# Reworked end of the kernel: final-norm gain applied block by block during the last down projection, row scaling split over two engines, output stored in halves

A Trainium2 kernel in raw Bass, reviewed for correctness before it was run.

## The reference

~~~python
import math
import jax, jax.numpy as jnp
from jax import lax
import numpy as np
D_MODEL = 2048
BATCH = 1
SEQ = 256
DEPTH = 2
CHUNK = 64
NORM_EPS = 1e-6
MLSTM_HEADS = 4
MLSTM_DQK = 128
MLSTM_DV = 256
GATE_SOFTCAP = 15.0
RET_HEADS = 4
RET_DK = 256
RET_DV = 256
ROPE_BASE = 10000.0
GDN_QK_HEADS = 16
GDN_V_HEADS = 32
GDN_DK = 128
GDN_DV = 128
CONV_WIDTH = 4
D_FF = -(-8 * D_MODEL // (3 * 256)) * 256
MLSTM_QK_W = MLSTM_HEADS * MLSTM_DQK
MLSTM_V_W = MLSTM_HEADS * MLSTM_DV
RET_QK_W = RET_HEADS * RET_DK
RET_V_W = RET_HEADS * RET_DV
L0_SPLITS = [MLSTM_QK_W, MLSTM_QK_W, MLSTM_V_W, MLSTM_V_W, 2 * MLSTM_HEADS,
             RET_QK_W, RET_QK_W, RET_V_W, RET_V_W]
L0_IN_W = sum(L0_SPLITS)
L0_MIX_W = MLSTM_V_W + RET_V_W
GDN_QK_W = GDN_QK_HEADS * GDN_DK
GDN_V_W = GDN_V_HEADS * GDN_DV
GDN_CONV_C = 2 * GDN_QK_W + GDN_V_W
L1_SPLITS = [GDN_CONV_C, GDN_V_W, GDN_V_HEADS, GDN_V_HEADS]
L1_IN_W = sum(L1_SPLITS)
kernel_name = 'hybrid_mlstm_retention_gdn_trunk'
def _rmsnorm(x, w):
    xf = x.astype(jnp.float32)
    y = xf * lax.rsqrt(jnp.mean(xf * xf, axis=-1, keepdims=True) + NORM_EPS)
    return (y * w.astype(jnp.float32)).astype(x.dtype)
def _head_rmsnorm(t):
    return t * lax.rsqrt(jnp.mean(t * t, axis=-1, keepdims=True) + NORM_EPS)
def _l2norm(t):
    return t * lax.rsqrt(jnp.sum(t * t, axis=-1, keepdims=True) + NORM_EPS)
def _split(h, sizes):
    return jnp.split(h, [int(c) for c in np.cumsum(sizes)[:-1]], axis=-1)
def _to_chunks(t):
    b, s, h, d = t.shape
    return t.reshape(b, s // CHUNK, CHUNK, h, d).transpose(0, 3, 1, 2, 4)
def _from_chunks(t):
    b, h, n, l, d = t.shape
    return t.transpose(0, 2, 3, 1, 4).reshape(b, n * l, h, d)
def _gate_chunks(t):
    b, s, h = t.shape
    return t.reshape(b, s // CHUNK, CHUNK, h).transpose(0, 3, 1, 2)
def _causal_mask(strict=False):
    return jnp.tril(jnp.ones((CHUNK, CHUNK), dtype=bool), -1 if strict else 0)
def _chunk_major(t):
    return jnp.moveaxis(t, 2, 0)
def _rotary(t, positions):
    d = t.shape[-1]
    inv_freq = ROPE_BASE ** (-jnp.arange(0, d, 2, dtype=jnp.float32) / d)
    ang = positions.astype(jnp.float32)[..., None] * inv_freq
    cos = jnp.cos(ang)[:, :, None, :]
    sin = jnp.sin(ang)[:, :, None, :]
    t1, t2 = t[..., 0::2], t[..., 1::2]
    return jnp.stack([t1 * cos - t2 * sin, t1 * sin + t2 * cos], axis=-1).reshape(t.shape)
def _mlstm_chunkwise(q, k, v, log_i, log_f):
    causal = _causal_mask()
    b_cum = jnp.cumsum(log_f, axis=-1)
    g = b_cum[..., -1]
    log_d = jnp.where(causal, b_cum[..., :, None] - b_cum[..., None, :] + log_i[..., None, :], -jnp.inf)
    m_intra = jnp.max(log_d, axis=-1)
    log_w = g[..., None] - b_cum + log_i
    m_w = jnp.max(log_w, axis=-1)
    bsz, nh, _, _, dk = q.shape
    dv = v.shape[-1]
    def step(carry, xs):
        c_mat, n_vec, m_run = carry
        q_c, k_c, v_c, lw_c, mw_c, g_c = xs
        qc_out = jnp.einsum('bhld,bhde->bhle', q_c, c_mat)
        qn_out = jnp.einsum('bhld,bhd->bhl', q_c, n_vec)
        m_new = jnp.maximum(g_c + m_run, mw_c)
        decay = jnp.exp(g_c + m_run - m_new)
        kw = k_c * jnp.exp(lw_c - m_new[..., None])[..., None]
        c_mat = decay[..., None, None] * c_mat + jnp.einsum('bhld,bhle->bhde', kw, v_c)
        n_vec = decay[..., None] * n_vec + jnp.sum(kw, axis=-2)
        return (c_mat, n_vec, m_new), (qc_out, qn_out, m_run)
    init = (jnp.zeros((bsz, nh, dk, dv), jnp.float32),
            jnp.zeros((bsz, nh, dk), jnp.float32),
            jnp.full((bsz, nh), -jnp.inf, dtype=jnp.float32))
    _, (qc, qn, m_prev) = lax.scan(
        step, init,
        (_chunk_major(q), _chunk_major(k), _chunk_major(v), _chunk_major(log_w), _chunk_major(m_w), _chunk_major(g)))
    qc = jnp.moveaxis(qc, 0, 2)
    qn = jnp.moveaxis(qn, 0, 2)
    m_prev = jnp.moveaxis(m_prev, 0, 2)
    m_inter = b_cum + m_prev[..., None]
    m_t = jnp.maximum(m_inter, m_intra)
    inter_scale = jnp.exp(m_inter - m_t)
    s = jnp.einsum('bhnld,bhnsd->bhnls', q, k) * jnp.exp(log_d - m_t[..., None])
    num = jnp.einsum('bhnls,bhnse->bhnle', s, v) + inter_scale[..., None] * qc
    den = jnp.sum(s, axis=-1) + inter_scale * qn
    return num / jnp.maximum(jnp.abs(den), jnp.exp(-m_t))[..., None]
def _retention_chunkwise(q, k, v, log_gamma):
    causal = _causal_mask()
    pos = jnp.arange(CHUNK, dtype=jnp.float32)
    rel = jnp.where(causal, pos[:, None] - pos[None, :], 0.0)
    d_intra = jnp.where(causal, jnp.exp(rel * log_gamma[:, None, None]), 0.0)
    scores = jnp.einsum('bhnld,bhnsd->bhnls', q, k) * d_intra[:, None]
    intra = jnp.einsum('bhnls,bhnse->bhnle', scores, v)
    lg = log_gamma[:, None]
    k_w = k * jnp.exp((CHUNK - 1 - pos) * lg)[:, None, :, None]
    q_w = q * jnp.exp((pos + 1) * lg)[:, None, :, None]
    chunk_decay = jnp.exp(CHUNK * log_gamma)[None, :, None, None]
    def step(r, xs):
        qw_c, kw_c, v_c = xs
        out = jnp.einsum('bhld,bhde->bhle', qw_c, r)
        r = chunk_decay * r + jnp.einsum('bhld,bhle->bhde', kw_c, v_c)
        return r, out
    bsz, nh, _, _, dk = q.shape
    init = jnp.zeros((bsz, nh, dk, v.shape[-1]), jnp.float32)
    _, inter = lax.scan(step, init, (_chunk_major(q_w), _chunk_major(k_w), _chunk_major(v)))
    return intra + jnp.moveaxis(inter, 0, 2)
def _gated_delta_chunkwise(q, k, v, log_alpha, beta):
    causal = _causal_mask()
    strict = _causal_mask(strict=True)
    g_cum = jnp.cumsum(log_alpha, axis=-1)
    decay = jnp.exp(jnp.where(causal, g_cum[..., :, None] - g_cum[..., None, :], -jnp.inf))
    k_beta = k * beta[..., None]
    a = jnp.where(strict, jnp.einsum('bhnld,bhnsd->bhnls', k_beta, k) * decay, 0.0)
    dv = v.shape[-1]
    rhs = jnp.concatenate([v * beta[..., None], k_beta * jnp.exp(g_cum)[..., None]], axis=-1)
    sol = lax.linalg.triangular_solve(a, rhs, left_side=True, lower=True, unit_diagonal=True)
    u, w = sol[..., :dv], sol[..., dv:]
    attn = jnp.where(causal, jnp.einsum('bhnld,bhnsd->bhnls', q, k) * decay, 0.0)
    q_g = q * jnp.exp(g_cum)[..., None]
    k_tail = k * jnp.exp(g_cum[..., -1:] - g_cum)[..., None]
    g_tot = jnp.exp(g_cum[..., -1])
    def step(s, xs):
        qg_c, w_c, u_c, attn_c, kt_c, gt_c = xs
        v_new = u_c - jnp.einsum('bhld,bhde->bhle', w_c, s)
        out = jnp.einsum('bhld,bhde->bhle', qg_c, s) + jnp.einsum('bhls,bhse->bhle', attn_c, v_new)
        s = gt_c[..., None, None] * s + jnp.einsum('bhld,bhle->bhde', kt_c, v_new)
        return s, out
    bsz, nh, _, _, dk = q.shape
    init = jnp.zeros((bsz, nh, dk, dv), jnp.float32)
    _, out = lax.scan(step, init, (_chunk_major(q_g), _chunk_major(w), _chunk_major(u),
                                   _chunk_major(attn), _chunk_major(k_tail), _chunk_major(g_tot)))
    return jnp.moveaxis(out, 0, 2)
def _causal_depthwise_conv(x, w):
    return lax.conv_general_dilated(
        x, w[:, None, :].astype(x.dtype), window_strides=(1,), padding=[(CONV_WIDTH - 1, 0)],
        dimension_numbers=('NWC', 'WIO', 'NWC'), feature_group_count=x.shape[-1])
def _mlstm_retention_mixer(h, positions, w_in, gate_bias, mlstm_norm, w_out):
    bsz, s, _ = h.shape
    f32 = jnp.float32
    proj = h @ w_in
    q_m, k_m, v_m, o_m, if_m, q_r, k_r, v_r, g_r = _split(proj, L0_SPLITS)
    q_m = q_m.reshape(bsz, s, MLSTM_HEADS, MLSTM_DQK).astype(f32) * (MLSTM_DQK ** -0.5)
    k_m = k_m.reshape(bsz, s, MLSTM_HEADS, MLSTM_DQK).astype(f32)
    v_m = v_m.reshape(bsz, s, MLSTM_HEADS, MLSTM_DV).astype(f32)
    gates = if_m.astype(f32) + gate_bias.astype(f32)
    gates = GATE_SOFTCAP * jnp.tanh(gates / GATE_SOFTCAP)
    log_i = gates[..., :MLSTM_HEADS]
    log_f = jax.nn.log_sigmoid(gates[..., MLSTM_HEADS:])
    h_m = _from_chunks(_mlstm_chunkwise(_to_chunks(q_m), _to_chunks(k_m), _to_chunks(v_m),
                                        _gate_chunks(log_i), _gate_chunks(log_f)))
    h_m = _head_rmsnorm(h_m) * mlstm_norm.astype(f32).reshape(MLSTM_HEADS, MLSTM_DV)
    h_m = jax.nn.sigmoid(o_m.astype(f32)) * h_m.reshape(bsz, s, MLSTM_V_W)
    q_r = _rotary(q_r.reshape(bsz, s, RET_HEADS, RET_DK).astype(f32), positions)
    k_r = _rotary(k_r.reshape(bsz, s, RET_HEADS, RET_DK).astype(f32), positions) * (RET_DK ** -0.5)
    v_r = v_r.reshape(bsz, s, RET_HEADS, RET_DV).astype(f32)
    log_gamma = jnp.log(1.0 - 2.0 ** (-5.0 - jnp.arange(RET_HEADS, dtype=f32)))
    y_r = _from_chunks(_retention_chunkwise(_to_chunks(q_r), _to_chunks(k_r), _to_chunks(v_r), log_gamma))
    y_r = _head_rmsnorm(y_r).reshape(bsz, s, RET_V_W) * jax.nn.silu(g_r.astype(f32))
    mixed = jnp.concatenate([h_m, y_r], axis=-1).astype(h.dtype)
    return mixed @ w_out
def _gated_deltanet_mixer(h, w_in, conv_w, a_log, dt_bias, norm_w, w_out):
    bsz, s, _ = h.shape
    f32 = jnp.float32
    proj = h @ w_in
    qkv, z, b_pre, a_pre = _split(proj, L1_SPLITS)
    qkv = jax.nn.silu(_causal_depthwise_conv(qkv, conv_w))
    q, k, v = _split(qkv, [GDN_QK_W, GDN_QK_W, GDN_V_W])
    rep = GDN_V_HEADS // GDN_QK_HEADS
    q = jnp.repeat(_l2norm(q.reshape(bsz, s, GDN_QK_HEADS, GDN_DK).astype(f32)), rep, axis=2) * (GDN_DK ** -0.5)
    k = jnp.repeat(_l2norm(k.reshape(bsz, s, GDN_QK_HEADS, GDN_DK).astype(f32)), rep, axis=2)
    v = v.reshape(bsz, s, GDN_V_HEADS, GDN_DV).astype(f32)
    beta = jax.nn.sigmoid(b_pre.astype(f32))
    log_alpha = -jnp.exp(a_log.astype(f32)) * jax.nn.softplus(a_pre.astype(f32) + dt_bias.astype(f32))
    o = _from_chunks(_gated_delta_chunkwise(_to_chunks(q), _to_chunks(k), _to_chunks(v),
                                            _gate_chunks(log_alpha), _gate_chunks(beta)))
    o = _head_rmsnorm(o) * norm_w.astype(f32)
    o = o.reshape(bsz, s, GDN_V_W) * jax.nn.silu(z.astype(f32))
    return o.astype(h.dtype) @ w_out
def _swiglu(h, w_gate, w_up, w_down):
    return (jax.nn.silu(h @ w_gate) * (h @ w_up)) @ w_down
def setup_inputs(seed: int = 0) -> dict:
    key = jax.random.key(seed)
    ks = jax.random.split(key, 32)
    f32 = jnp.float32
    def dense(k, fan_in, fan_out):
        return jax.random.normal(k, (fan_in, fan_out), f32) * (fan_in ** -0.5)
    def gain(k, n):
        return 1.0 + 0.02 * jax.random.normal(k, (n,), f32)
    x = jax.random.normal(ks[0], (BATCH, SEQ, D_MODEL), f32)
    positions = jnp.broadcast_to(jnp.arange(SEQ, dtype=jnp.int32)[None, :], (BATCH, SEQ))
    i_bias = 0.1 * jax.random.normal(ks[1], (MLSTM_HEADS,), f32)
    f_bias = jnp.linspace(3.0, 6.0, MLSTM_HEADS, dtype=f32) + 0.1 * jax.random.normal(ks[2], (MLSTM_HEADS,), f32)
    dt = jnp.exp(jax.random.uniform(ks[3], (GDN_V_HEADS,), f32, minval=math.log(1e-3), maxval=math.log(1e-1)))
    return {
        'x': x,
        'positions': positions,
        'l0_norm_mix': gain(ks[4], D_MODEL),
        'l0_w_in': dense(ks[5], D_MODEL, L0_IN_W),
        'l0_gate_bias': jnp.concatenate([i_bias, f_bias]),
        'l0_mlstm_norm': gain(ks[6], MLSTM_V_W),
        'l0_w_out': dense(ks[7], L0_MIX_W, D_MODEL),
        'l0_norm_ffn': gain(ks[8], D_MODEL),
        'l0_w_gate': dense(ks[9], D_MODEL, D_FF),
        'l0_w_up': dense(ks[10], D_MODEL, D_FF),
        'l0_w_down': dense(ks[11], D_FF, D_MODEL),
        'l1_norm_mix': gain(ks[12], D_MODEL),
        'l1_w_in': dense(ks[13], D_MODEL, L1_IN_W),
        'l1_conv_w': jax.random.normal(ks[14], (CONV_WIDTH, GDN_CONV_C), f32) * (CONV_WIDTH ** -0.5),
        'l1_a_log': jnp.log(jax.random.uniform(ks[15], (GDN_V_HEADS,), f32, minval=1.0, maxval=16.0)),
        'l1_dt_bias': dt + jnp.log(-jnp.expm1(-dt)),
        'l1_gdn_norm': gain(ks[16], GDN_DV),
        'l1_w_out': dense(ks[17], GDN_V_W, D_MODEL),
        'l1_norm_ffn': gain(ks[18], D_MODEL),
        'l1_w_gate': dense(ks[19], D_MODEL, D_FF),
        'l1_w_up': dense(ks[20], D_MODEL, D_FF),
        'l1_w_down': dense(ks[21], D_FF, D_MODEL),
        'final_norm': gain(ks[22], D_MODEL),
    }
def reference(x, positions, l0_norm_mix, l0_w_in, l0_gate_bias, l0_mlstm_norm, l0_w_out,
              l0_norm_ffn, l0_w_gate, l0_w_up, l0_w_down,
              l1_norm_mix, l1_w_in, l1_conv_w, l1_a_log, l1_dt_bias, l1_gdn_norm, l1_w_out,
              l1_norm_ffn, l1_w_gate, l1_w_up, l1_w_down, final_norm):
    norm_mix = [l0_norm_mix, l1_norm_mix]
    norm_ffn = [l0_norm_ffn, l1_norm_ffn]
    ffn = [(l0_w_gate, l0_w_up, l0_w_down), (l1_w_gate, l1_w_up, l1_w_down)]
    for layer in range(DEPTH):
        h = _rmsnorm(x, norm_mix[layer])
        if layer % 2 == 0:
            x = x + _mlstm_retention_mixer(h, positions, l0_w_in, l0_gate_bias, l0_mlstm_norm, l0_w_out)
        else:
            x = x + _gated_deltanet_mixer(h, l1_w_in, l1_conv_w, l1_a_log, l1_dt_bias, l1_gdn_norm, l1_w_out)
        h = _rmsnorm(x, norm_ffn[layer])
        x = x + _swiglu(h, *ffn[layer])
    return _rmsnorm(x, final_norm)
_drawn_inputs = setup_inputs
def setup_inputs(seed=0):
    import zlib
    import numpy as np
    out = dict(_drawn_inputs(seed))
    spreads = {}
    factors = {'l0_mlstm_norm': 6.029,
     'l0_norm_ffn': 3.506,
     'l1_norm_mix': 3.893,
     'l1_gdn_norm': 6.219,
     'l1_norm_ffn': 14.561,
     'final_norm': 8.017}
    for name, (base, spread) in spreads.items():
        noise = np.random.default_rng([zlib.crc32(name.encode()), seed]).standard_normal(out[name].shape)
        drawn = base * np.exp(spread * noise) if base else spread * noise
        out[name] = __import__('jax').numpy.asarray(drawn.astype(out[name].dtype))
    for name, factor in factors.items():
        out[name] = (out[name] * factor).astype(out[name].dtype)
    return out
~~~

## The kernel before

This version passed the check below.

Parts that the change does not touch are left out, as marked.

~~~python
from contextlib import ExitStack
import numpy as np
import concourse.bass as bass
from concourse import mybir
F32 = mybir.dt.float32
F32R = mybir.dt.float32r
I32 = mybir.dt.int32
ALU = mybir.AluOpType
ACT = mybir.ActivationFunctionType
AX = mybir.AxisListType
P = 128
SEQ, D = 256, 2048
M = SEQ // P
KT = D // P
FF = -(-8 * D // (3 * 256)) * 256
FKT = FF // P
NB = 512
EPS = 1e-6
SLOTS = 4
MH, MDQK, MDV = 4, 128, 256
RH, RD = 4, 256
QKH, VH, GD = 16, 32, 128
CW = 4
ROUNDS = 4
LEAF = 32
HQ, HV = QKH // ROUNDS, VH // ROUNDS
SOFTCAP = 15.0
NEG = -1e30
TWO_PI = [6.28125, np.floor((2 * np.pi - 6.28125) * 2 ** 20) / 2 ** 20]
TWO_PI = [float(v) for v in TWO_PI + [2 * np.pi - sum(TWO_PI)]]
PI_BELOW = 3.1415925
# ... lines 32 to 35 left out
GW = (8, 64)
HALF = P // 2
CONST_PARTS = [("ident", 128), ("upto", 128), ("after", 128), ("ones", 128), ("neg", 384),
               ("low_up", 256), ("decay", RH * 256), ("freq", 128),
               ("leaf_eye", LEAF * LEAF // 2)]
CONST_AT = {}
# ... lines 42 to 45 left out
CONST_W = _n
# ... lines 47 to 71 left out
PHASES = [("l0a", KT // 2, 4), ("l0b", KT // 2, 2), ("l0c", KT // 2, 8), ("out0", KT // 2, 4), ("gu0", KT // 2, 2 * FF // NB),
# ... lines 73 to 80 left out
UNIT_END, BLOCK_END = _u, _b
MLSTM_HEAD = ["rows", "d_psum", "d_max", "d_exp", "s_psum", "s_prod", "st_psum", "st_copy", "num_psum", "num_div"]
# ... lines 83 to 91 left out
AHEAD = 2
L0_SLOTS = ([0, 3, 5, 7, 9, 16, 17, 33, 35, 37, 39, 41, 43, 45, 47]
            + [49, 50, 51, 53, 54, 55, 56, 57, 59, 60, 61, 62, 64, 65, 66, 67, 71, 73, 75, 76, 77])
GATES_AT = 6
O_SLOTS = [183, 186, 189]
Z_BLOCK = 16
Z_GATED = [146, 149, 164, 167, 173, 181, 189]
GDN_GATE_STEPS = ["raw", "exp", "log1p", "sums", "sums_exp", "neg"]
GATE_AT = {s: i + 1 for i, s in enumerate(GDN_GATE_STEPS)}
ROUND_AT = [20, 57, 94, 131]
ROUND_SLOTS = 43
# ... lines 103 to 106 left out
D_AT = counts(0, 1)
TOK_AT = counts(K, V0, Q, V1)
GRAM_AT = counts("kk", "kq")
ROOT_AT = counts("k", "q")
LEAF_AT = counts("T", "TT")
LEVEL_PSUM = counts("q32_0", "q32_1", "T32_0", "T32_1", "q64_0", "q64_1", "TT64_0", "TT64_1")
LEVEL_COPY = counts("q32_0", "q32_1", "q64_0", "q64_1")
LEVEL_SUB = counts("T32_0", "T32_1", "TT64_0", "TT64_1")
END_PSUM = counts("vn0", "s", "o0", "ks", "qs", "vn1", "o1")
END_ACT = counts("vn0", "s", "qs", "vn1")
END_DVE = counts("o0", "rhs1", "o1")
def build(nc, A, out):
    with ExitStack() as ctx:
        def sb(name, shape, dt=F32):
            return ctx.enter_context(nc.sbuf_tensor(name, shape, dt))
        def sem(name):
            return ctx.enter_context(nc.semaphore(name))
# ... lines 124 to 139 left out
        C = {name: const[:, lo:hi] for name, (lo, hi) in CONST_AT.items()}
# ... lines 141 to 150 left out
        KB = 1024
# ... lines 152 to 184 left out
        ET = at(56 * KB, [P, M, HV, P])
        A_ = at(64 * KB, [P, M, HV, P])
# ... lines 187 to 189 left out
        TT = at(72 * KB, [P, M, HV, P])
# ... lines 191 to 203 left out
        o_dram = nc.dram_tensor("o_rounds", (SEQ, VH * GD), F32, kind="Internal").ap()
        O_ORDER = [0, 2, 1, 3]
        O_AT = [3, 1, 2, 0]
# ... lines 207 to 212 left out
        acc = [ctx.enter_context(nc.psum_tensor(f"acc{i}", [P, M, NB], F32)) for i in range(2)]
        aux = [ctx.enter_context(nc.psum_tensor(f"aux{i}", [P, 2 * NB], F32)) for i in range(2)]
# ... lines 215 to 261 left out
        leaf_set = sem("leaf_set")
        tt_zero = sem("tt_zero")
        tt_in = sem("tt_in")
        t_in = sem("t_in")
        k_tail_set = sem("k_tail_set")
        lev_psum = sem("lev_psum")
        lev_copy = sem("lev_copy")
        lev_sub = sem("lev_sub")
        end_psum = sem("end_psum")
        end_act = sem("end_act")
        end_dve = sem("end_dve")
        o_sq = sem("o_sq")
        o_mean = sem("o_mean")
        o_root = sem("o_root")
        o_normed = sem("o_normed")
        o_stored = sem("o_stored")
        o_loaded = [sem(f"o_loaded{r}") for r in range(ROUNDS - 1)]
        gated = sem("gated")
        o_tr = sem("o_tr")
        o_hi = sem("o_hi")
        o_lo = sem("o_lo")
        epi_step = sem("epi_step")
        l1_const = sem("l1_const")
        out_done = sem("out_done")
        def col_block(w, col):
            return w.rearrange("(k p) n -> p k n", p=P)[:, :, bass.ds(col, NB)]
        NORM_OF = {"out0": 1, "dn0": 2, "out1": 3, "dn1": 4}
        def l0_slots(mixer, w):
            if w in L0_SLOTS:
                next(mixer)
        def rounds(gdn, u):
            for r in range(ROUNDS):
                if 0 <= u - ROUND_AT[r] < ROUND_SLOTS:
                    gdn(r, u - ROUND_AT[r])
        tokens = lambda c: slice(c * P, (c + 1) * P)
        head = lambda h: slice(h * P, (h + 1) * P)
        flat = lambda t: t.rearrange("p a b -> p (a b)")
        quarter = lambda b: slice(b * LEAF, (b + 1) * LEAF)
        small = lambda slot, a, n: gate_t[:, slot, a:a + n]
        of_round = lambda slot, r, c: gate_t[:, slot, 32 * c + HV * r:32 * c + HV * r + HV]
        conv_tile = lambda r, b: (QKH + HQ * r, 2 * QKH + HV * r, HQ * r, 2 * QKH + HV * r + 4)[b]
        conv_out = (qkT[:, 4:8], vT, qkT[:, 0:4], vT)
        block = ctx.enter_context(nc.Block())
        @block.sync
        def _(sp):
            def unit(w, u, j, col):
                sp.wait_ge(lo_done, u - (SLOTS - 1))
                sp.dma_start(wraw[:, j % SLOTS, :].rearrange("p (k n) -> p k n", k=2),
                             col_block(w, col)[:, 2 * j:2 * j + 2, :]).then_inc(raw_in[j % SLOTS], 16)
            def first_unit(w, col, j):
                sp.dma_start(wraw[:, j, :].rearrange("p (k n) -> p k n", k=2),
                             col_block(w, col)[:, 2 * j:2 * j + 2, :]).then_inc(raw_in[j], 16)
            def phase(name, n_body, lo, hi, cols, tiles=range(64)):
                upb = UPB[name]
                with sp.Fori(lo, hi) as i:
                    for b, (wt, col) in enumerate(cols(i)):
                        for j in range(upb):
                            u = UNIT0[name] + (i * n_body + b) * upb + j
                            sp.wait_ge(lo_done, u - (SLOTS - 1))
                            s = (b * upb + j) % SLOTS
                            sp.dma_start(wraw[:, s, :].rearrange("p (k n) -> p k n", k=2),
                                         col_block(wt, col)[:, tiles[2 * j]:tiles[2 * j] + 2, :]).then_inc(raw_in[s], 16)
            def gate_columns(w, col, layer):
                sp.dma_start(gw_raw[layer][:].rearrange("p (k n) -> p k n", k=KT),
                             w.rearrange("(k p) n -> p k n", p=P)[:, :, col:col + GW[layer]]).then_inc(gw_in, 16)
            sp.dma_start(const[:, 0:P], A["shape_constants"][:, 0:P]).then_inc(first_in, 16)
            sp.dma_start(gains[:], A["gains"].rearrange("p (n k) -> p n k", n=4)).then_inc(first_in, 16)
            def first_x(n):
                sp.dma_start(x[:, :, n * NB:(n + 1) * NB], A["x"].rearrange("a (m p) n -> p (a m) n", p=P)[:, :, n * NB:(n + 1) * NB]
# ... lines 331 to 340 left out
            for j in (4, 5):
                unit(w0, j, j, L0_COLS[0])
            sp.dma_start(const[:, P:], A["shape_constants"][:, P:]).then_inc(consts_in, 16)
            sp.dma_start(gate_t[:, 9, 0:2].bitcast(I32), A["positions"]
                         ).then_inc(consts_in, 16)
            sp.dma_start(gate_t[:, 8, 0:8], A["l0_gate_bias"].rearrange("(a n) -> a n", a=1).to_broadcast([P, 8])
                         ).then_inc(consts_in, 16)
            sp.dma_start(mnorm[:], A["l0_mlstm_norm"].rearrange("(a n) -> a n", a=1).to_broadcast([P, MH * MDV])
                         ).then_inc(consts_in, 16)
            gate_columns(w0, L0_GATES, 0)
            for j in range(6, 2 * UPB["l0a"]):
# ... lines 352 to 361 left out
            l1_cols = [c for r in range(ROUNDS) for c in (2048 + 512 * r, 4096 + 1024 * r, 512 * r, 4096 + 1024 * r + NB)]
            l1_cols += [8192 + NB * n for n in range(2 * ROUNDS)]
            for b, col in enumerate(l1_cols):
                if b == 1:
                    sp.wait_ge(unit_used, UNIT0["l1"])
                    gate_columns(w1, L1_GATES, 1)
                    sp.dma_start(gnorm[:], A["l1_gdn_norm"].rearrange("(n a) -> n a", a=1)).then_inc(l1_const, 16)
                    sp.dma_start(conv_w[:], A["conv"].rearrange("p (c w) -> p c w", w=CW)).then_inc(l1_const, 16)
                    for n, g in enumerate(("l1_a_log", "l1_dt_bias")):
                        sp.dma_start(gate_t[:, 8, 32 * n:32 * n + 32], A[g].rearrange("(a n) -> a n", a=1).to_broadcast([P, 32])
                                     ).then_inc(l1_const, 16)
                for j in range(UPB["l1"]):
                    unit(w1, UNIT0["l1"] + b * UPB["l1"] + j, j, col)
            phase("out1", 2, 0, 2, lambda i: [(A["l1_w_out"], i * 2 * NB + b * NB) for b in range(2)], OUT1_W)
            phase("gu1", 2, 0, FF // NB, lambda i: [(A["l1_w_gate"], i * NB), (A["l1_w_up"], i * NB)])
            down1 = lambda i: [(A["l1_w_down"], i * 2 * NB + b * NB) for b in range(2)]
            phase("dn1", 2, 0, 1, down1)
            sp.wait_ge(unit_used, UNIT0["dn1"])
            sp.dma_start(fgain[:], A["final_norm"].rearrange("(a n) -> a n", a=1).to_broadcast([P, D])
                         ).then_inc(consts_in, 16)
            phase("dn1", 2, 1, 2, down1)
            for m in range(M):
                sp.wait_ge(epi_step, m + 1)
                sp.dma_start(out[m * P:(m + 1) * P, :], x[:, m, :]).then_inc(out_done, 16)
            sp.wait_ge(out_done, 16 * M)
        @block.gpsimd
        def _(pool):
            def keep_x(name):
                with pool.Fori(0, 2) as i:
                    for b in range(2):
                        pool.wait_ge(acc_read[b], i + (BLOCK0[name] // 2 + 1))
                        nc.gpsimd.tensor_copy(x[:, :, bass.ds(i * 2 * NB + b * NB, NB)], xs[:]).then_inc(xs_copied, 1)
            def decay_rows(r):
                for c in range(M):
                    nc.gpsimd.tensor_tensor(lam[:, c], C["after"].unsqueeze(1).to_broadcast([P, HV, P]),
                                            of_round(1, r, c).unsqueeze(2).to_broadcast([P, HV, P]), ALU.mult
                                            ).then_inc(lam_set, 1)
            def gdn(r):
                pool.wait_ge(a_set, D_AT(r, 1))
                nc.gpsimd.memset(TT[:], 0.0).then_inc(tt_zero, 1)
                pool.wait_ge(eat_psum, D_AT(r, 1))
                nc.gpsimd.memset(T[:], 0.0)
                pool.wait_ge(leaf_set, LEAF_AT(r, "T"))
                for b in range(3):
                    pool.drain()
                    a = nc.gpsimd.tensor_copy(T[quarter(b), :, :, quarter(b)].rearrange("p c h j -> p (c h) j"), leaf_T[quarter(b), :, :])
                a.then_inc(t_in, 1)
                pool.wait_ge(lev_psum, LEVEL_PSUM(r, "q64_0"))
                pool.wait_ge(tok_copy, TOK_AT(r, K))
                nc.gpsimd.tensor_tensor(k_tail[:].rearrange("p (k e) n -> p k e n", e=2),
                                        k_tok[:, 0, :].rearrange("p (k n) -> p k n", n=P).unsqueeze(2).to_broadcast([P, HQ, 2, P]),
                                        of_round(5, r, 0).rearrange("p (k e) -> p k e", e=2).unsqueeze(3).to_broadcast([P, HQ, 2, P]),
                                        ALU.mult).then_inc(k_tail_set, 1)
                if r < ROUNDS - 1:
                    pool.wait_ge(lev_psum, LEVEL_PSUM(r, "TT64_1"))
                    decay_rows(r + 1)
                    pool.wait_ge(o_normed, r + 1)
                    pool.dma_start(o_dram[:, r * HV * GD:(r + 1) * HV * GD].rearrange("(m p) n -> p m n", p=P), o_r[:]
                                   ).then_inc(o_stored, 16)
            keep_x("out0")
            keep_x("dn0")
            pool.wait_ge(gate_step, GATE_AT["log1p"])
            decay_rows(0)
            for r in range(ROUNDS):
                gdn(r)
            keep_x("out1")
            keep_x("dn1")
        @block.tensor
        def _(pe):
            def hi_products(pair, k, hi, lo, slot, kk, first):
                wh = whi[:, slot, kk * NB:(kk + 1) * NB]
                for m in range(M):
                    tok = slice(m * P, (m + 1) * P)
                    nc.tensor.matmul(pair[m], hi[:, k, tok], wh, start=first, stop=False)
                    nc.tensor.matmul(pair[m], lo[:, k, tok], wh, start=False, stop=False)
            def lo_products(pair, k, k_last, hi, slot, kk):
                wl = wlo[:, slot, kk * NB:(kk + 1) * NB]
                for m in range(M):
                    mm = nc.tensor.matmul(pair[m], hi[:, k, m * P:(m + 1) * P], wl, start=False, stop=k_last)
                return mm
            def gemm_block(name, base_u, base_b, hi, lo, slot0, parity, midway=None, fresh=False, between=None, tiles=range(64)):
                upb = UPB[name]
                if not fresh:
                    pe.wait_ge(acc_read[parity], base_b)
                for j in range(upb):
                    pair = [acc[parity][:, m, :] for m in range(M)]
                    slot = (slot0 + j) % SLOTS
                    pe.wait_ge(hi_done, base_u + (j + 1))
# ... lines 450 to 489 left out
            def residual_phase(name, hi, lo, transposed, tiles=range(64), last_f=None, between=None):
                done = 4 * (NORM_OF[name] - 1)
                def xt(i, b):
                    def f():
                        pe.wait_ge(acc_read[1 - b], i + (BLOCK0[name] // 2 + b))
                        pe.wait_ge(xlo_done, i * 2 + (done + b + 3))
                        transposes(xs_tile, aux[0], 4).then_inc(xt_ready, 1)
# ... lines 497 to 500 left out
                if transposed:
                    pe.wait_ge(xlo_done, done + 4 + 3)
            def last_x_block(name):
                def between(w):
                    if w == 1:
                        pe.wait_ge(acc_read[1], BLOCK0[name] // 2 + 2)
                        transposes(xs_tile, aux[0], 4).then_inc(xt_ready, 1)
                    if w == 5:
                        pe.wait_ge(xlo_done, 4 * (NORM_OF[name] + 1))
                return between
            def ffn(name, after, n0):
                def tr(i):
                    def f():
                        pe.wait_ge(acc_read[1], i + BLOCK0[name] // 2)
                        if n0 or not isinstance(i, int) or i > 1:
                            pe.wait_ge(flo_done, i + (n0 - 1))
# ... lines 517 to 525 left out
            def projected(blocks):
                for b in range(2):
                    pe.wait_ge(acc_read[b], blocks // 2)
            def l0_mixer():
                pe.wait_ge(consts_in, 16 * 4)
                for i in range(2 * M):
                    yield
# ... lines 533 to 598 left out
            def gdn(r, s):
                def conv_transposes(b, to):
                    pe.wait_ge(acc_read[b % 2], (BLOCK0["l1"] + 4 * r + b) // 2 + 1)
                    transposes(lambda m, t: qkv[:, m, b * NB + t * P:b * NB + (t + 1) * P], to, 4).then_inc(conv_tr, 1)
                def token_major(b, to):
# ... lines 604 to 800 left out
        def _(act):
            def body(name, i, n_body, hook):
                upb = UPB[name]
                for b in range(n_body):
                    for j in range(upb):
# ... lines 806 to 808 left out
                        if not (isinstance(i, int) and i * n_body * upb + UNIT0[name] + w < SLOTS):
                            act.wait_ge(unit_used, i * (n_body * upb) + (UNIT0[name] + w - SLOTS + 1))
                        nc.scalar.activation(whi[:, s, :], wraw[:, s, :], ACT.Copy).then_inc(hi_done, 1)
                        hook(i, b, j)
            def gate_hi(layer):
                act.wait_ge(gw_in, 16 * (layer + 1))
                nc.scalar.activation(gw_hi[layer][:], gw_raw[layer][:], ACT.Copy).then_inc(gw_hi_done, 1)
            def gates_copy(layer):
                act.wait_ge(gw_used, layer + 1)
                w = GW[layer]
                nc.scalar.activation(gates_T[layer][0:w, :], aux4[2][0:w, 0:SEQ], ACT.Copy).then_inc(gates_out, 1)
            def copy_out(name, n, parity, dst, func=ACT.Copy):
                act.wait_ge(unit_used, n * UPB[name] + (UNIT0[name] + UPB[name]))
                for m in range(M):
                    a = nc.scalar.activation(dst(m), acc[parity][:, m, :], func, scale=rstd[:, m:m + 1])
                return a.then_inc(acc_read[parity], 1)
            def root(norm):
                act.wait_ge(mean_done, norm + 1)
                nc.scalar.activation(rms[:], mean[:], ACT.Sqrt, bias=epsc[:, 0:1], scale=1.0 / D).then_inc(rms_done, 1)
                act.wait_ge(rstd_done, norm + 1)
            def squares_of(n, src):
                for m in range(M):
                    a = nc.scalar.activation(aux[1][:, m * NB:(m + 1) * NB], src(m), ACT.Square,
                                             accum_out=ssq[:, m, bass.ds(n, 1)])
                return a
            def x_hi(norm, n, xt):
                act.wait_ge(xt_ready, n + (4 * norm + 1))
                for t in range(4):
                    a = nc.scalar.activation(hT_hi[:, bass.ds(n * 4 + t, 1), :].rearrange("p a b -> p (a b)"),
                                             xt[:, t * SEQ:(t + 1) * SEQ], ACT.Copy,
                                             scale=gains[:, norm, bass.ds(n * 4 + t, 1)])
                return a
            def x_block(norm, n, src):
                a = squares_of(n, src)
                if norm < 4:
                    a = x_hi(norm, n, aux[0])
                a.then_inc(xhi_done, 1)
            def residual_phase(name, first_block=lambda j: None):
                norm = NORM_OF[name]
                def hook(i, b, j):
                    if isinstance(i, int) and i == 0 and b == 0:
                        first_block(j)
                    if j == 7 and not (b == 0 and isinstance(i, int) and i == 0):
                        n = i * 2 + (b - 1)
                        act.drain()
                        act.wait_ge(acc_read[1 - b], i + (BLOCK0[name] // 2 + b))
                        x_block(norm, n, lambda m: xs[:, m, :])
                body(name, 0, 2, hook)
                with act.Fori(1, 2) as i:
                    body(name, i, 2, hook)
            def last_x_block(name):
                act.drain()
                act.wait_ge(acc_read[1], BLOCK0[name] // 2 + 2)
                x_block(NORM_OF[name], 3, lambda m: xs[:, m, :])
            def ffn(name, after, n0):
# ... lines 864 to 867 left out
                def hook(i, b, j):
# ... lines 869 to 873 left out
                    if b == 1 and j == 3:
                        if not (first and n0 == 0):
                            act.wait_ge(acc_read[1], i + BLOCK0[name] // 2)
                        copy_out(name, i * 2, 0, lambda m: sg[:, m, :], ACT.Silu)
                    if b == 0 and j == 7 and not first:
# ... lines 879 to 1004 left out
            def gdn(r, s):
# ... lines 1006 to 1023 left out
                def turned(c):
                    act.wait_ge(eat_psum, D_AT(r, c))
                    nc.scalar.activation(ET[:, c].rearrange("p h n -> p (h n)"), aux[1][:, :], ACT.Copy).then_inc(et_copy, 1)
                def value_rows(b):
                    act.wait_ge(tok_tr, TOK_AT(r, b))
# ... lines 1029 to 1052 left out
                if s == 5:
                    nc.scalar.activation(small(2, 8, 8), small(2, 0, 8), ACT.Sqrt, bias=epsc[:, 0:1], scale=1.0).then_inc(root_set, 1)
                if s == 7:
                    turned(1)
# ... lines 1057 to 1084 left out
                if s == 24:
                    act.wait_ge(tok_tr, TOK_AT(r, Q))
                    squares(Q, 24)
                    nc.scalar.activation(small(2, 32, 8), small(2, 24, 8), ACT.Sqrt, bias=epsc[:, 1:2], scale=float(GD)).then_inc(root_set, 1)
                if s == 26:
                    tap(V1)
# ... lines 1091 to 1101 left out
                if s == 32:
                    act.wait_ge(end_psum, END_PSUM(r, "vn0"))
                    nc.scalar.activation(o_r[:, 0, :], aux[0][:, :], ACT.Copy).then_inc(end_act, 1)
                if s == 33:
                    if not r:
                        act.wait_ge(xs_copied, 8)
                    act.wait_ge(end_psum, END_PSUM(r, "s"))
                    nc.scalar.activation(flat(St), aux[0][:, :], ACT.Copy).then_inc(end_act, 1)
                if s == 34:
                    act.wait_ge(end_psum, END_PSUM(r, "qs"))
# ... lines 1112 to 1114 left out
                if s == 35:
                    act.wait_ge(end_psum, END_PSUM(r, "vn1"))
                    nc.scalar.activation(o_r[:, 1, :], aux[0][:, :], ACT.Copy).then_inc(end_act, 1)
                if s == 38:
                    act.wait_ge(end_dve, END_DVE(r, "o1"))
# ... lines 1120 to 1125 left out
                if s == 40:
                    act.wait_ge(o_mean, r + 1)
                    nc.scalar.activation(small(6, 16, 16), small(6, 16, 16), ACT.Sqrt, bias=epsc[:, 0:1], scale=1.0 / GD).then_inc(o_root, 1)
            def load_o(r):
                act.dma_start(o_z[r][:], o_dram[:, r * HV * GD:(r + 1) * HV * GD].rearrange("(m p) n -> p m n", p=P)
# ... lines 1131 to 1141 left out
            def o_split(n):
                act.wait_ge(o_tr, 2 * n + 2)
                for g in range(2):
                    t = O_AT[O_ORDER[n]] * HV + 4 * g
                    nc.scalar.activation(oT_hi[:, t:t + 4, :].rearrange("p a b -> p (a b)"), aux[g][:, :], ACT.Copy, scale=gnorm[:, 0:1]
                                         ).then_inc(o_hi, 1)
            def hook_l1(i, b, j):
                w = b * UPB["l1"] + j
                if w == 3:
                    last_x_block("dn0")
                if w == 4:
                    root(2)
                if w == GATES_AT:
                    gate_hi(1)
                if w == GATES_AT + 4:
                    gates_copy(1)
                if w in (GATES_AT + 7, GATES_AT + 12):
                    next(gates, None)
                if j == 3 and 1 <= b <= Z_BLOCK:
                    qkv_out(b - 1)
                if j == (5 if b == Z_BLOCK + 4 else 3) and b > Z_BLOCK:
                    z_out(b - Z_BLOCK - 1)
                rounds(gdn, w - AHEAD)
                if w - AHEAD in O_SLOTS:
                    o_split(O_SLOTS.index(w - AHEAD))
            body("l1", 0, 24, hook_l1)
            def last_round(j):
                if j == 3:
                    z_out(7)
                if j == 7:
                    o_split(3)
            residual_phase("out1", last_round)
            last_f = ffn("gu1", "out1", FF // NB)
            residual_phase("dn1", last_f)
            last_x_block("dn1")
            root(4)
        @block.vector
        def _(dve):
            V = nc.vector
            def body(name, i, n_body, hook):
                upb = UPB[name]
                for b in range(n_body):
                    for j in range(upb):
                        w = b * upb + j
                        s = w % SLOTS
                        dve.wait_ge(hi_done, i * (n_body * upb) + (UNIT0[name] + w + 1))
                        if not (isinstance(i, int) and i * n_body * upb + UNIT0[name] + w < SLOTS):
                            dve.wait_ge(unit_used, i * (n_body * upb) + (UNIT0[name] + w - SLOTS + 1))
                        V.tensor_tensor(wlo[:, s, :], wraw[:, s, :], whi[:, s, :].bitcast(F32), ALU.subtract).then_inc(lo_done, 1)
                        hook(i, b, j)
            def gate_lo(layer):
                dve.wait_ge(gw_hi_done, layer + 1)
                V.tensor_tensor(gw_lo[layer][:], gw_raw[layer][:], gw_hi[layer][:].bitcast(F32), ALU.subtract
                                ).then_inc(gw_lo_done, 1)
            def recip(norm):
                dve.wait_ge(rms_done, norm + 1)
                V.reciprocal(rstd[:], rms[:]).then_inc(rstd_done, 1)
                dve.drain()
            def x_lo(norm, n):
                dve.wait_ge(xhi_done, n + (4 * norm + 1))
                xt = aux[0] if norm else first_xt[n]
                if norm < 4:
                    for t in range(4):
                        a = V.scalar_tensor_tensor(
                            hT_lo[:, bass.ds(n * 4 + t, 1), :].rearrange("p a b -> p (a b)"),
                            xt[:, t * SEQ:(t + 1) * SEQ], gains[:, norm, bass.ds(n * 4 + t, 1)],
                            hT_hi[:, bass.ds(n * 4 + t, 1), :].rearrange("p a b -> p (a b)").bitcast(F32),
                            op0=ALU.mult, op1=ALU.subtract)
                    a.then_inc(xlo_done, 1)
            def mean_square():
                V.tensor_reduce(mean[:], ssq[:], AX.X, ALU.add).then_inc(mean_done, 1)
            def residual_phase(name, first_block=lambda j: None):
                norm = NORM_OF[name]
                def add(n, parity):
                    dve.wait_ge(unit_used, n * UPB[name] + (UNIT0[name] + UPB[name]))
                    if not (norm == 1 and isinstance(n, int) and n == 0):
                        dve.wait_ge(xs_copied, n + 4 * (norm - 1))
                    dve.wait_ge(xhi_done, n + 4 * norm)
                    V.tensor_tensor(xs[:], acc[parity][:, :, :], x[:, :, bass.ds(n * NB, NB)], ALU.add
                                    ).then_inc(acc_read[parity], 1)
                def hook(i, b, j):
                    if b == 0 and isinstance(i, int) and i == 0:
                        first_block(j)
                        return
                    if j == 3:
                        add(i * 2 + (b - 1), (b + 1) % 2)
                    if j == 7:
                        x_lo(norm, i * 2 + (b - 1))
                body(name, 0, 2, hook)
                with dve.Fori(1, 2) as i:
                    body(name, i, 2, hook)
                def last_x_block(j):
                    if j == 1:
                        add(3, 1)
                    if j == 3:
                        x_lo(norm, 3)
                        mean_square()
                    if j == 4:
                        recip(norm)
                return last_x_block
            def ffn(name, after, last_x_block, n0):
                norm = NORM_OF[after]
                def up(i):
                    dve.wait_ge(acc_read[0], i + BLOCK0[name] // 2)
                    dve.wait_ge(unit_used, i * (2 * UPB[name]) + UNIT0[name])
                    if isinstance(i, int) and i == 1:
                        dve.wait_ge(xs_copied, 4 * norm)
                    else:
                        dve.wait_ge(ft_ready, i + (n0 - 1))
                    for m in range(M):
                        a = V.scalar_tensor_tensor(prod[:, m, :], acc[1][:, m, :], rstd[:, m:m + 1], sg[:, m, :],
                                                   op0=ALU.mult, op1=ALU.mult)
                    a.then_inc(acc_read[1], 1)
                def f_lo(i):
                    dve.wait_ge(fhi_done, i + n0)
                    V.tensor_tensor(fT_lo[:, bass.ds(i * 4 - 4, 4), :].rearrange("p a b -> p (a b)"), aux[1][:, :],
                                    fT_hi[:, bass.ds(i * 4 - 4, 4), :].rearrange("p a b -> p (a b)").bitcast(F32), ALU.subtract
                                    ).then_inc(flo_done, 1)
                def hook(i, b, j):
# ... lines 1261 to 1297 left out
            V.memset(epsc[:, 0:1], EPS)
            V.memset(epsc[:, 1:2], GD * EPS).then_inc(eps_set, 1)
            dve.wait_ge(first_in, 16 * 2)
            x_lo(0, 0)
# ... lines 1302 to 1308 left out
            def projected(blocks):
                for b in range(2):
                    dve.wait_ge(acc_read[b], blocks // 2)
            def head_norm(base, gate_col, row, heads=range(4)):
                if heads[0] == 0:
# ... lines 1314 to 1349 left out
            def l0_mixer():
                dve.wait_ge(consts_in, 16 * 4)
                V.tensor_copy(col(9, 2, 4), gate_t[:, 9, 0:2].bitcast(I32))
                dve.drain()
# ... lines 1354 to 1358 left out
                MAGIC = 12582912.0
# ... lines 1360 to 1443 left out
                for g in range(4):
                    if g == 2:
                        yield
                        l0("r_sq")
                        dve.wait_ge(acc_read[0], BLOCK0["out0"] // 2)
                        head_norm(VR, GR, None, range(0, 2))
                    if g == 3:
                        yield
                        l0("mix2_lo")
                        dve.wait_ge(acc_read[1], BLOCK0["out0"] // 2)
                        head_norm(VR, GR, None, range(2, 4))
                    yield
# ... lines 1456 to 1503 left out
            def gdn(r, s):
# ... lines 1505 to 1508 left out
                def conv(b):
# ... lines 1510 to 1519 left out
                    a.then_inc(conv_sum, 1)
                def masked(step, src, half, to):
                    dve.wait_ge(gram, GRAM_AT(r, step))
                    V.tensor_tensor(to[:].rearrange("p c k n -> p (c k) n"), src[:, :].rearrange("p (k n) -> p k n", n=P),
# ... lines 1524 to 1627 left out
                if s == 41:
# ... lines 1629 to 1633 left out
                    o = o_r[:].rearrange("p c (h n) -> p (c h) n", n=GD)
                    V.tensor_tensor(o, o, small(6, 48, 16).unsqueeze(2).to_broadcast([P, M * HV, GD]), ALU.mult).then_inc(o_normed, 1)
            def gate(n):
                if n == 6:
                    dve.drain()
                elif n % 2 == 0:
                    dve.wait_ge(o_loaded[n // 2], 16)
                dve.wait_ge(acc_read[n % 2], (BLOCK0["l1"] + Z_BLOCK) // 2 + n // 2 + 1)
                o = o_z[n // 2][:, :, n % 2 * NB:(n % 2 + 1) * NB]
                V.tensor_tensor(o, o, zs[n][:], ALU.mult).then_inc(gated, 1)
# ... lines 1644 to 1650 left out
            def hook_l1(i, b, j):
                w = b * UPB["l1"] + j
                if b == 0:
                    last_x_block(j)
                if w == GATES_AT:
                    gate_lo(1)
                if w in (GATES_AT + 6, GATES_AT + 8, GATES_AT + 13):
                    next(gates, None)
                if w in Z_GATED:
                    gate(Z_GATED.index(w))
                rounds(gdn, w - AHEAD)
                if w - AHEAD in O_SLOTS:
                    o_split(O_SLOTS.index(w - AHEAD))
            body("l1", 0, 24, hook_l1)
            def last_round(j):
                if j == 5:
                    gate(7)
                if j == 9:
                    o_split(3)
            last_x_block = residual_phase("out1", last_round)
            last_f = ffn("gu1", "out1", last_x_block, FF // NB)
            last_x_block = residual_phase("dn1", last_f)
            for j in (1, 3, 4):
                last_x_block(j)
            dve.wait_ge(xs_copied, 16)
            dve.wait_ge(consts_in, 16 * 5)
            for m in range(M):
                V.scalar_tensor_tensor(x[:, m, :], x[:, m, :], rstd[:, m:m + 1], fgain[:], op0=ALU.mult, op1=ALU.mult
                                       ).then_inc(epi_step, 1)
WEIGHTS = ["x", "l0_w_in", "l0_gate_bias", "l0_mlstm_norm", "l0_w_out", "l0_w_gate", "l0_w_up", "l0_w_down",
           "l1_w_in", "l1_a_log", "l1_dt_bias", "l1_gdn_norm", "l1_w_out", "l1_w_gate", "l1_w_up", "l1_w_down",
           "final_norm"]
def layout(inputs):
    arrays = {f"in_{name}": np.ascontiguousarray(inputs[name]) for name in WEIGHTS}
    gains = [np.asarray(inputs[n]).reshape(KT, P).T for n in ("l0_norm_mix", "l0_norm_ffn", "l1_norm_mix", "l1_norm_ffn")]
    arrays["in_gains"] = np.ascontiguousarray(np.concatenate(gains, 1))
    conv = np.asarray(inputs["l1_conv_w"]).reshape(CW, -1, P)
    arrays["in_conv"] = np.ascontiguousarray(conv.transpose(2, 1, 0).reshape(P, -1))
    arrays["in_positions"] = np.ascontiguousarray(np.asarray(inputs["positions"]).reshape(M, P).T)
    arrays["in_shape_constants"] = shape_constants()
    return arrays
def kernel(**inputs):
    import concourse.bacc as bacc
    from concourse.bass_utils import run_bass_kernel_spmd
    nc = bacc.Bacc("TRN2", target_bir_lowering=False, num_devices=1)
    arrays = layout(inputs)
    aps = {name[3:]: nc.dram_tensor(name, a.shape, mybir.dt.from_np(a.dtype), kind="ExternalInput").ap()
           for name, a in arrays.items()}
    out = nc.dram_tensor("out_y", (SEQ, D), F32, kind="ExternalOutput").ap()
    build(nc, aps, out)
# ... lines 1701 to 1703 left out
~~~

## The change

The change shortens the tail after the last down projection. The first three residual blocks of `x` are multiplied by the final-norm gain while later weight units still stream in, so for them only the per-row `rstd` scaling remains at the end. VectorE scales token tile 0 and ScalarE scales token tile 1, each in two halves, and SP stores each half as soon as it is ready. The square-root table is touched early on ScalarE, and GpSimd no longer copies the last block because VectorE writes it straight from `xs` with the gain applied.

~~~diff
--- before.py
+++ after.py
@@ -279,10 +279,11 @@
         gated = sem("gated")
         o_tr = sem("o_tr")
         o_hi = sem("o_hi")
         o_lo = sem("o_lo")
-        epi_step = sem("epi_step")
+        epi_step = [sem(f"epi_step{m}") for m in range(M)]
         l1_const = sem("l1_const")
+        x_gained = sem("x_gained")
         out_done = sem("out_done")
         def col_block(w, col):
             return w.rearrange("(k p) n -> p k n", p=P)[:, :, bass.ds(col, NB)]
         NORM_OF = {"out0": 1, "dn0": 2, "out1": 3, "dn1": 4}
@@ -379,12 +380,14 @@
             sp.wait_ge(unit_used, UNIT0["dn1"])
             sp.dma_start(fgain[:], A["final_norm"].rearrange("(a n) -> a n", a=1).to_broadcast([P, D])
                          ).then_inc(consts_in, 16)
             phase("dn1", 2, 1, 2, down1)
-            for m in range(M):
-                sp.wait_ge(epi_step, m + 1)
-                sp.dma_start(out[m * P:(m + 1) * P, :], x[:, m, :]).then_inc(out_done, 16)
-            sp.wait_ge(out_done, 16 * M)
+            half = lambda n: slice(n * D // 2, (n + 1) * D // 2)
+            for n in range(2):
+                for m in range(M):
+                    sp.wait_ge(epi_step[m], n + 1)
+                    sp.dma_start(out[m * P:(m + 1) * P, half(n)], x[:, m, half(n)]).then_inc(out_done, 16)
+            sp.wait_ge(out_done, 16 * 2 * M)
         @block.gpsimd
         def _(pool):
             def keep_x(name):
                 with pool.Fori(0, 2) as i:
@@ -424,9 +427,11 @@
             decay_rows(0)
             for r in range(ROUNDS):
                 gdn(r)
             keep_x("out1")
-            keep_x("dn1")
+            for n in range(3):
+                pool.wait_ge(acc_read[n % 2], BLOCK0["dn1"] // 2 + n // 2 + 1)
+                nc.gpsimd.tensor_copy(x[:, :, n * NB:(n + 1) * NB], xs[:]).then_inc(xs_copied, 1)
         @block.tensor
         def _(pe):
             def hi_products(pair, k, hi, lo, slot, kk, first):
                 wh = whi[:, slot, kk * NB:(kk + 1) * NB]
@@ -1172,10 +1177,15 @@
                     o_split(3)
             residual_phase("out1", last_round)
             last_f = ffn("gu1", "out1", FF // NB)
             residual_phase("dn1", last_f)
+            nc.scalar.activation(gate_t[:, 9, 0:1], epsc[:, 0:1], ACT.Sqrt)
             last_x_block("dn1")
             root(4)
+            act.wait_ge(x_gained, 4)
+            for n in range(2):
+                nc.scalar.activation(x[:, 1, n * D // 2:(n + 1) * D // 2], x[:, 1, n * D // 2:(n + 1) * D // 2], ACT.Copy, scale=rstd[:, 1:2]
+                                     ).then_inc(epi_step[1], 1)
         @block.vector
         def _(dve):
             V = nc.vector
             def body(name, i, n_body, hook):
@@ -1218,16 +1228,24 @@
                         dve.wait_ge(xs_copied, n + 4 * (norm - 1))
                     dve.wait_ge(xhi_done, n + 4 * norm)
                     V.tensor_tensor(xs[:], acc[parity][:, :, :], x[:, :, bass.ds(n * NB, NB)], ALU.add
                                     ).then_inc(acc_read[parity], 1)
+                def x_gain(n):
+                    dve.wait_ge(consts_in, 16 * 5)
+                    dve.wait_ge(xs_copied, n + 13)
+                    part = x[:, :, bass.ds(n * NB, NB)]
+                    V.tensor_tensor(part, part, fgain[:, bass.ds(n * NB, NB)].unsqueeze(1).to_broadcast([P, M, NB]), ALU.mult
+                                    ).then_inc(x_gained, 1)
                 def hook(i, b, j):
                     if b == 0 and isinstance(i, int) and i == 0:
                         first_block(j)
                         return
                     if j == 3:
                         add(i * 2 + (b - 1), (b + 1) % 2)
                     if j == 7:
                         x_lo(norm, i * 2 + (b - 1))
+                        if norm == 4:
+                            x_gain(i * 2 + (b - 1))
                 body(name, 0, 2, hook)
                 with dve.Fori(1, 2) as i:
                     body(name, i, 2, hook)
                 def last_x_block(j):
@@ -1669,15 +1687,16 @@
                     o_split(3)
             last_x_block = residual_phase("out1", last_round)
             last_f = ffn("gu1", "out1", last_x_block, FF // NB)
             last_x_block = residual_phase("dn1", last_f)
-            for j in (1, 3, 4):
-                last_x_block(j)
-            dve.wait_ge(xs_copied, 16)
-            dve.wait_ge(consts_in, 16 * 5)
-            for m in range(M):
-                V.scalar_tensor_tensor(x[:, m, :], x[:, m, :], rstd[:, m:m + 1], fgain[:], op0=ALU.mult, op1=ALU.mult
-                                       ).then_inc(epi_step, 1)
+            last_x_block(1)
+            dve.drain()
+            V.tensor_tensor(x[:, :, 3 * NB:], xs[:], fgain[:, 3 * NB:].unsqueeze(1).to_broadcast([P, M, NB]), ALU.mult).then_inc(x_gained, 1)
+            last_x_block(3)
+            last_x_block(4)
+            for n in range(2):
+                V.tensor_scalar(x[:, 0, n * D // 2:(n + 1) * D // 2], x[:, 0, n * D // 2:(n + 1) * D // 2], rstd[:, 0:1], None, ALU.mult
+                                ).then_inc(epi_step[0], 1)
 WEIGHTS = ["x", "l0_w_in", "l0_gate_bias", "l0_mlstm_norm", "l0_w_out", "l0_w_gate", "l0_w_up", "l0_w_down",
            "l1_w_in", "l1_a_log", "l1_dt_bias", "l1_gdn_norm", "l1_w_out", "l1_w_gate", "l1_w_up", "l1_w_down",
            "final_norm"]
 def layout(inputs):
~~~

## The check

The check is the build for the chip, then a run in the instruction-level simulator with its race detector on. The run must end, and the outputs must be finite and agree with the reference within bounds. The ways it can end:

A. it passes
B. a data race: two accesses to the same memory (SBUF, PSUM or DRAM) that nothing orders, a PSUM bank conflict among them
C. a semaphore race: a wait that different increments can meet, or an increment or clear that is not ordered with a wait and can change what the wait sees
D. deadlock or hang: instructions wait on each other for ever, whether the build finds the cycle, the simulator stops, or the run times out
E. NaN or inf turns up in an output or on the way
F. wrong values: finite, but they differ from the reference by more than the check allows
G. a read of memory that was never written or still holds another tile's data, or an access out of bounds
H. the build refuses the kernel: no space, an operand or instruction that the hardware rules do not allow, or a check of the builder such as low-precision accumulation
I. the chip stops the program with an error

## The review, before the run

**Least trusted place: the new wait on `fgain` inside the `dn1` stream.** The old code waited with `dve.wait_ge(consts_in, 16 * 5)` after all of `dn1`. Now `x_gain` carries that wait and is called from `hook` at `j == 7`, first at `i = 0, b = 1`.

The four early constant loads bring `consts_in` to 64. The fifth increment is the `fgain` load. SP issues it after `phase("dn1", 2, 0, 1, down1)`, and the change leaves that order alone.

Counts, relative to `UNIT0["dn1"]`:
- `FF` is 5632, so `FKT` is 44. A unit carries two k-tiles (`tiles[2 * j]:tiles[2 * j] + 2`), so `UPB["dn1"]` is 22. The first SP phase must issue units 0 to 43.
- SP issues unit u only after `sp.wait_ge(lo_done, u - (SLOTS - 1))`, that is, `lo_done >= u - 3`.
- VectorE alone raises `lo_done`, once per unit, before calling `hook`. At `b = 1, j = 7` the unit is 22 + 7 = 29, so `lo_done` stands at 30.
- VectorE then blocks in `x_gain(0)` until `consts_in` reaches 80.
- SP can issue unit 33 (needs 30) but not unit 34 (needs 31). Ten units, 34 to 43, still stand before the `fgain` load.

SP waits for VectorE's `lo_done`, and VectorE waits for an SP load queued behind that wait. No other engine raises either semaphore. ScalarE runs out of raw units and PE runs out of split weights, so all stop. The ring has only four slots, so it cannot absorb a 14-unit gap. Issuing `fgain` before the first `dn1` phase, or after its first block, would break the cycle. The load's own guard, `unit_used >= UNIT0["dn1"]`, does not require its present place.

**The other parts look sound.**
- `xs_copied`: it stands at 12 before `dn1`, and three copies bring it to 15. `add(n)` needs n + 12, at most 15. `x_gain(n)` needs n + 13, at most 15. Both are met.
- The unrolled GpSimd copies wait on `acc_read[n % 2]` at `BLOCK0["dn1"] // 2 + n // 2 + 1`, the same values as the old loop's.
- `x_gain(n)` runs after the copy of block n. `add(n + 1)` reads a different block of `x`.
- Last block: `dve.drain()` stands between the add into `xs` and the VectorE read of `xs`. ScalarE only reads `xs` in `last_x_block`, so the two readers do not conflict.
- `x_gained`: three from `x_gain` plus one for the last block makes four, raised by VectorE alone. ScalarE waits for 4 before it scales `x[:, 1]`.
- `rstd`: `root(4)` waits for `rstd_done` before ScalarE uses it. VectorE drains in `recip`.
- `epi_step`: one semaphore per token tile, each raised twice by a single engine. SP waits for n + 1, so increments from two engines cannot be confused.
- Stores: four DMAs of 16 each match `sp.wait_ge(out_done, 16 * 2 * M)`.
- Shapes: `fgain[...].unsqueeze(1).to_broadcast([P, M, NB])` matches `[P, M, NB]`. The halves of 1024 columns tile D exactly.
- The early `Sqrt` writes `gate_t[:, 9, 0:1]`, which held positions for layer 0. No visible code reads it this late.
- Numerics: (x · gain) · rstd replaces (x · rstd) · gain in fp32, which differs only by rounding.
- Build: the new operands are SBUF fp32 with matching start partitions. GpSimd touches no PSUM.

The epilogue ordering could pass once reached, but the run stops about two thirds of the way through the first half of `dn1`.

Chances: A 4%, B 2%, C 1%, D 90%, E 0.5%, F 1%, G 0.5%, H 1%, I 0%.

Forecast: D

## The result

The version deadlocked.

~~~text
DeadlockException: Deadlock detected!
simulate(): machine quiescent with 42 timeline(s) still parked — deadlock:
  core 0 I-12772: parked on DeviceAcquire { device: Engine { engine: PE, component: WAIT_STAGE }, role: OTHER, parts: DeviceParts { mask: 65535, mode: 0 } }
  core 0 I-12772: parked on SemWait { wait: SyncWait { sync_type: semaphore, id: 105, ant_name: Some("lo_done"), wait_mode: sem_ge_imm, wait_value: Some(871), wait_reg: None }, receive_overhead_ns: 29 }
  core 0 I-12773: parked on DeviceAcquire { device: Engine { engine: PE, component: WAIT_STAGE }, role: OTHER, parts: DeviceParts { mask: 65535, mode: 0 } }
  core 0 I-12774: parked on DeviceAcquire { device: Engine { engine: PE, component: WAIT_STAGE }, role: OTHER, parts: DeviceParts { mask: 65535, mode: 0 } }
  core 0 I-12775: parked on DeviceAcquire { device: Engine { engine: PE, component: WAIT_STAGE }, role: OTHER, parts: DeviceParts { mask: 65535, mode: 0 } }
  core 0 I-12777: parked on DeviceAcquire { device: Engine { engine: PE, component: WAIT_STAGE }, role: OTHER, parts: DeviceParts { mask: 65535, mode: 0 } }
  core 0 I-12778: parked on DeviceAcquire { device: Engine { engine: PE, component: WAIT_STAGE }, role: OTHER, parts: DeviceParts { mask: 65535, mode: 0 } }
  core 0 I-12779: parked on DeviceAcquire { device: Engine { engine: PE, component: WAIT_STAGE }, role: OTHER, parts: DeviceParts { mask: 65535, mode: 0 } }
  core 0 I-12780: parked on DeviceAcquire { device: Engine { engine: PE, component: WAIT_STAGE }, role: OTHER, parts: DeviceParts { mask: 65535, mode: 0 } }
  core 0 I-1279
~~~

## The repair

A later version passed the same check. Against the failing version:

~~~diff
--- before.py
+++ after.py
@@ -1237,20 +1237,23 @@
                                     ).then_inc(x_gained, 1)
                 def hook(i, b, j):
                     if b == 0 and isinstance(i, int) and i == 0:
                         first_block(j)
                         return
                     if j == 3:
                         add(i * 2 + (b - 1), (b + 1) % 2)
                     if j == 7:
                         x_lo(norm, i * 2 + (b - 1))
-                        if norm == 4:
-                            x_gain(i * 2 + (b - 1))
+                    if norm == 4 and not (isinstance(i, int) and i == 0):
+                        if j == 9:
+                            x_gain(i * 2 + (b - 2))
+                        if b == 1 and j == 12:
+                            x_gain(i * 2)
                 body(name, 0, 2, hook)
                 with dve.Fori(1, 2) as i:
                     body(name, i, 2, hook)
                 def last_x_block(j):
                     if j == 1:
                         add(3, 1)
                     if j == 3:
                         x_lo(norm, 3)
                         mean_square()
~~~

## Why

The wait on the final-norm gain was moved to a point that VectorE reaches before SP can issue the load it waits for.

**The load, in SP's order.** SP runs `phase("dn1", 2, 0, 1, down1)`, then `sp.wait_ge(unit_used, UNIT0["dn1"])`, then the `fgain` load, then `phase("dn1", 2, 1, 2, down1)`. The first phase is two blocks of 22 units. Before each unit stands `sp.wait_ge(lo_done, u - (SLOTS - 1))`, with `SLOTS = 4`. The four earlier constant loads leave `consts_in` at 64, and only the `fgain` load takes it to 80.

**The wait, in VectorE's order.** `body` raises `lo_done` for a unit, then calls `hook`, then goes on to the next unit. In trip `i = 0`, block `b = 1`, at `j == 7`, `hook` calls `x_lo` and then `x_gain(0)`. The first line of `x_gain` is `dve.wait_ge(consts_in, 16 * 5)`. The next `lo_done` increment stands after this call.

**The number in the message.** The visible rows of `PHASES` give 32 + 16 + 64 + 32 + 176 = 320 units up to `gu0`. The other rows are left out. Taking 4 × 22 for `dn0`, 24 × 8 for `l1`, 4 × 16 for `out1` and 22 × 8 for `gu1` gives `UNIT0["dn1"]` = 840. The unit at `b = 1, j = 7` is 840 + 22 + 7 = 869, so VectorE has raised `lo_done` to 870 when it enters the hook.

- SP may issue unit 873, which needs 870. It stops before unit 874, which needs 871. The `fgain` load stands behind unit 883.
- VectorE waits for `consts_in` to reach 80, which needs that load. In the printed code only VectorE raises `lo_done`.
- PE needs the split of unit 870, which is `lo_done` at 871.

The tool prints I-12772, which its first line ties to PE, parked on `lo_done` with `wait_value: Some(871)`. PE is a bystander of the two-party cycle, but its value fits a VectorE stop after the increment for unit 869 and before the one for unit 870.

**The repair.** It removes the call from the `j == 7` branch and excludes the `i = 0` trip with `not (isinstance(i, int) and i == 0)`. In trip 1 the calls are:

- `x_gain(0)` at `b = 0, j = 9`
- `x_gain(1)` at `b = 1, j = 9`
- `x_gain(2)` at `b = 1, j = 12`

VectorE reaches these calls only with weights that SP issues after the `fgain` load in its own program order. The wait can then depend only on a DMA already issued, so the cycle is gone and not merely hidden. The three calls still come in block order and need `xs_copied` at 13, 14 and 15. Each follows the `add` at `j == 3` that lets GpSimd copy its block.

**What has no part in it.** The repair leaves alone the split `epi_step`, the GpSimd copies, the early `Sqrt`, the scaling on two engines, the half stores and the direct write of the last block. With them unchanged, the check passes. `x_lo` also stays at `j == 7`.

**Not settled.** The printed message breaks off before any SP or VectorE line, so their waits are derived from the code. PE's own `lo_done` wait lies in lines left out. Moving the load earlier instead is not run.

## On a chip

Yes, by the code: SP would hold the load behind a `lo_done` value that VectorE raises only after the load lands, and nothing in this depends on timing. The Trainium skill's page "Debugging Trainium Hangs" names an unsatisfiable set of semaphore waits as a cause of kernel hangs, and its page "DMA: Bandwidth & Descriptors" says that a DMA's semaphore wait is held on the issuing sequencer before dispatch. The run would be expected to end in the execution timeout; it was not run on a chip.

## The review in hindsight

The review named the cause and chose the right letter. The deciding step was to follow the wait back to its increment in the other engine's program order and count the units between: "SP can issue unit 33 (needs 30) but not unit 34 (needs 31)." Its relative count of 30 is 870 in absolute units, one below the 871 on which PE is parked.

One side remark needs a limit. "The load's own guard, `unit_used >= UNIT0["dn1"]`, does not require its present place" is true of the guard, but does not show that the guard is the only condition on when the memory of `fgain` may be overwritten. The line that places `fgain` in memory is left out, and the load's position behind the first phase also orders it after that phase's `lo_done` waits. Whether an earlier load would be free of a race is therefore open. The repair moved the wait and kept the load where it was. This does not touch the forecast.

## What to carry to other kernels

When a wait is moved earlier, into a loop that feeds a ring, find the instruction that raises its semaphore and list everything ahead of it in the issuing engine's program order. If any of those waits needs a count that the moved waiter raises only after the moved wait, the two block each other. For a ring, compare the gap in units with the ring's depth to see whether that is so; here 14 units were still unsplit and the ring held four. Check whether the waiter reaches the new place only with data issued after the load it waits for; that rules out this cycle, while the other waits at that place need their own check.
